# A change to a kernel

A Trainium2 kernel in raw Bass. Each change is traced through the code before it is run; then its result is given, and at the end why.

## The inputs

From the reference program:

~~~python
D_MODEL = 1024
BATCH = 1
SEQ = 1024
DEPTH = 1
SSM_HEADDIM = 64
SSM_HEADS = 16
SSM_INNER = SSM_HEADS * SSM_HEADDIM
SSM_GROUPS = 2
SSM_HPG = SSM_HEADS // SSM_GROUPS
SSM_STATE = 64
CONV_K = 4
CHUNK = 128
CONV_DIM = SSM_INNER + 2 * SSM_GROUPS * SSM_STATE
ATT_HEADS = 8
ATT_HEADDIM = 128
ATT_INNER = ATT_HEADS * ATT_HEADDIM
Q_BLOCK = 128
N_BRANCHES = 2
EPS = 1e-6
IN_SPLITS = (SSM_INNER, CONV_DIM, SSM_HEADS, ATT_INNER, ATT_INNER, ATT_INNER, ATT_INNER, ATT_HEADS, N_BRANCHES * D_MODEL)
IN_COLS = int(sum(IN_SPLITS))
CHUNK_2 = 64
D_MIX = D_MODEL
HEAD_DIM = 64
ATT_WIDTH = 3 * D_MIX // 8
ATT_HEADS_2 = ATT_WIDTH // HEAD_DIM
ATT_PAST_CHUNKS = 8
ATT_BAND = (ATT_PAST_CHUNKS + 1) * CHUNK_2
REL_CLIP = 128
ML_WIDTH = 3 * D_MIX // 8
ML_HEADS = ML_WIDTH // HEAD_DIM
CONV_WIDTH = 4
GLA_WIDTH = D_MIX - ATT_WIDTH - ML_WIDTH
GLA_HEADS = 4
GLA_DV = GLA_WIDTH // GLA_HEADS
GLA_DK = GLA_DV // 2
GLA_KW = GLA_HEADS * GLA_DK
GLA_RANK = 16
GLA_TAU = 16.0
def setup_inputs(seed=0):
    out = dict(first_inputs(seed))
    for name, value in second_inputs(seed + 1).items():
        if name != "x":
            out[name + "_2"] = value
    return out
def setup_inputs(seed=0):
    import zlib
    import numpy as np
    out = dict(_drawn_inputs(seed))
    spreads = {}
    factors = {'b_ada': 6.868,
     'norm_w': 3.819,
     'conv_b': 8.0,
     'd_skip': 129.427,
     'ssm_norm_w': 5.922,
     'b_gate': 21.34,
     'b_alpha_2': 4.986,
     'rel_bias_2': 8.0,
     'ml_norm_g_2': 3.247}
    for name, (base, spread) in spreads.items():
        noise = np.random.default_rng([zlib.crc32(name.encode()), seed]).standard_normal(out[name].shape)
        drawn = base * np.exp(spread * noise) if base else spread * noise
        out[name] = __import__('jax').numpy.asarray(drawn.astype(out[name].dtype))
    for name, factor in factors.items():
        out[name] = (out[name] * factor).astype(out[name].dtype)
    return out
~~~

## The kernel

This version passes the check below. Parts that the changes do not touch are left out, as marked.

~~~python
from contextlib import ExitStack
import concourse.bass as bass
from concourse import mybir
F32 = mybir.dt.float32
F32R = mybir.dt.float32r
ALU = mybir.AluOpType
ACT = mybir.ActivationFunctionType
AX = mybir.AxisListType
P = 128
T = 1024
D = 1024
KT = D // P
NT = T // P
HALF = 512
# ... lines 15 to 20 left out
CONV_K = 4
XBC_TILES = (SSM_HEADS * SSM_P + 2 * SSM_G * SSM_N) // P
# ... lines 23 to 30 left out
PAIRS = 3
# ... lines 32 to 51 left out
def _count(table, sizes):
    at = 0
    for name, rows in sizes:
        table[name] = (at, at + rows)
        at += rows
    return at
NVEC1 = _count(VEC1, [("b_ada", 24), ("norm_w", 8), ("conv_w", CONV_K * XBC_TILES), ("conv_b", XBC_TILES),
                      ("ssm_norm_w", 8), ("b_gate", 16), ("final_norm_w", 8), ("c", 8)])
NVEC2 = _count(VEC2, [("norm_g_2", 8), ("conv_w_2", CONV_K * 2 * PAIRS), ("b_alpha_2", 1), ("final_g_2", 8),
# ... lines 61 to 77 left out
def build(nc, io, out):
    ctx = ExitStack()
    with ctx:
# ... lines 81 to 87 left out
        big = KT * T * 4
        at_ha, at_ya = base, base + 2 * big
# ... lines 90 to 94 left out
        class Region:
            def __init__(self, at, end):
                self.at, self.end = at, end
            def __call__(self, name, shape, dt=F32):
                size = 4
                for s in shape[1:]:
                    size *= s
                t = nc.alloc_sbuf_tensor_at(name, shape, dt, offset=self.at)
                self.at += (size + 31) // 32 * 32
                assert self.at <= self.end, (name, self.at, self.end)
                return t
# ... lines 106 to 120 left out
        ident = cst("ident", [P, P])
        ones = cst("ones", [P, P])
        causal01 = cst("causal01", [P, P])
        vec1 = cst("vec1", [P, NVEC1])
        vec2 = cst("vec2", [P, NVEC2])
        ada = cst("ada", [P, 24])
        a1 = cst("a1", [P, 8])
        silu_c = cst("silu_c", [P, 8])
        dskip = cst("dskip", [P, 8])
        zero_col = cst("zero_col", [P, 1])
        eps_col = cst("eps_col", [P, 1])
# ... lines 132 to 141 left out
        acc = psum("acc", [P, 2, 2 * HALF])
        work = psum("work", [P, 4, HALF])
# ... lines 144 to 169 left out
        def end_stage(eng, i):
            eng.drain().then_inc(stage_done, 1)
        def begin_stage(eng, i):
            eng.wait_ge(stage_done, 4 * i)
        ticks = {}
        def wait_here(eng, s, value):
            eng.wait_ge(s, value)
            if eng not in ticks:
                ticks[eng] = sem(f"tick{len(ticks)}")
            eng.sem_inc(ticks[eng], 1)
        def load_w(sp, n, src, adv=0):
            if n >= 2:
                wait_here(sp, lo_done, n - 1 + 2 * adv)
            sp.dma_start(w_raw[:, n % 2, :, :], src).then_inc(w_loaded[n % 2], 16)
        def split_hi(act, n, adv=0):
# ... lines 185 to 187 left out
            act.activation(w_hi[:, n % 2, :, :], w_raw[:, n % 2, :, :], ACT.Copy).then_inc(hi_done, 1)
# ... lines 189 to 206 left out
        def project_part(pe, n, part, m, adv=0):
# ... lines 208 to 212 left out
            for k in range(kpart * KT // 2, (kpart + 1) * KT // 2):
                passes = [(w_hi, ha_hi), (w_hi, ha_lo), (w_lo, ha_hi)]
                for i, (w, x) in enumerate(passes):
                    mm = pe.matmul(acc[:, 0, half * HALF:(half + 1) * HALF], w[:, n % 2, k, :],
                                   x[:, k, half * HALF:(half + 1) * HALF],
# ... lines 218 to 220 left out
        def read_half(act, n, half, m, dst, adv=0):
# ... lines 222 to 225 left out
            s = slice(half * HALF, (half + 1) * HALF)
            return act.activation(dst[:, s], acc[:, 0, s], ACT.Copy).then_inc(fill_free, 1)
        def projected(eng, n, adv=0):
            eng.wait_ge(mm_done, n + 1 + 2 * adv)
# ... lines 230 to 232 left out
        class Norm:
# ... lines 234 to 239 left out
            def act(self, act, x, sq, root, beside=lambda f: None):
                for f in range(KT):
# ... lines 242 to 244 left out
                    act.activation(sq[:, f % 2, :], x[:, f, :], ACT.Square).then_inc(self.squared, 1)
                self.act_root(act, root)
            def act_root(self, act, root):
                act.wait_ge(self.summed, self.tiles + KT)
                act.activation(root[:, :], work[:, 0:2, :], ACT.Sqrt,
                               bias=eps_col[:, :], scale=1.0 / D).then_inc(self.rooted, 1)
            def pe(self, pe, sq_of):
                for f in range(KT):
                    pe.wait_ge(self.squared, self.tiles + f + 1)
                    for h in range(2):
                        mm = pe.matmul(work[:, h, :], ones[:, :], sq_of(f)[:, h * HALF:(h + 1) * HALF],
# ... lines 256 to 260 left out
        class Softplus:
# ... lines 262 to 265 left out
            def act(self, act, u, e, relu):
# ... lines 267 to 270 left out
                act.activation(e, e, ACT.Exp, scale=-1.0).then_inc(self.exped, 1)
# ... lines 272 to 281 left out
            def dve_series(self, dve, relu, s, s2, p):
                dve.tensor_scalar(p, s2, 1.0 / 15, None, ALU.mult)
                for c in (13, 11, 9, 7, 5, 3):
                    dve.drain()
                    dve.scalar_tensor_tensor(p, p, 1.0 / c, s2, ALU.add, ALU.mult)
                dve.drain()
                dve.scalar_tensor_tensor(p, p, 1.0, s, ALU.add, ALU.mult)
                dve.drain()
# ... lines 290 to 296 stand in the diff
        rows2 = ar("rows2", [P, P])
        ss0 = ar("ss0", [P, NT])
        root0 = ar("root0", [P, NT])
# ... lines 300 to 307 stand in the diff
        pair_loaded = [sem(f"pair_loaded{i}") for i in range(4)]
        vec_loaded, col_loaded = sem("vec_loaded"), sem("col_loaded")
        consts = sem("consts")
        vec_turned, vec_ready = sem("vec_turned"), sem("vec_ready")
        xt_turned = sem("xt_turned")
        xt_act, xt_dve = sem("xt_act"), sem("xt_dve")
        x_rooted, x_scaled, xn_turned = sem("x_rooted"), sem("x_scaled"), sem("xn_turned")
        xn_act, xn_dve = sem("xn_act"), sem("xn_dve")
        silu_c_done, ada_mul = sem("silu_c_done"), sem("ada_mul")
# ... lines 317 to 323 stand in the diff
                  ("ssm_norm_w", io["ssm_norm_w"]), ("b_gate", io["b_gate"]),
                  ("final_norm_w", io["final_norm_w"]), ("c", io["c"].rearrange("a d -> (a d)"))]
            v2 = [("norm_g_2", io["norm_g_2"].rearrange("a d -> (a d)")),
                  ("conv_w_2", io["conv_w_2"].rearrange("a j c -> (a j c)")),
                  ("b_alpha_2", io["b_alpha_2"].rearrange("a d -> (a d)")), ("final_g_2", io["final_g_2"]),
                  ("ml_norm_g_2", io["ml_norm_g_2"].rearrange("a d -> (a d)")),
                  ("gla_norm_g_2", io["gla_norm_g_2"].rearrange("a d -> (a d)"))]
            for rows, table, vs in ((rows1, VEC1, v1), (rows2, VEC2, v2)):
                for name, src in vs:
                    a, b = table[name]
                    yield rows[a:b, :], src.rearrange("(r p) -> r p", p=P)
        VECS = len(VEC1) + len(VEC2)
        def sp_0(sp):
# ... lines 337 to 354 stand in the diff
            sp.dma_start(sp_bias[0:SSM_HEADS, :], io["dt_bias"].rearrange("(h a) -> h a", a=1)).then_inc(col_loaded, 16)
            sp.dma_start(sp_bias[32:32 + FOX_HEADS, :], io["b_f"].rearrange("(h a) -> h a", a=1)).then_inc(col_loaded, 16)
            sp.dma_start(neg_a[:, :], io["a_log"].rearrange("(h a) -> h a", a=1)).then_inc(col_loaded, 16)
            bg = io["b_gates_2"].rearrange("a (h b) -> (a h) b", b=1)
            sp.dma_start(gate_bias2[0:ML_HEADS, :], bg[0:ML_HEADS, :]).then_inc(col_loaded, 16)
            sp.dma_start(gate_bias2[32:32 + ML_HEADS, :], bg[ML_HEADS:2 * ML_HEADS, :]).then_inc(col_loaded, 16)
            sp.dma_start(w_alpha[64:64 + GLA_RANK, :], io["w_alpha_2"].rearrange("a r k -> (a r) k")).then_inc(col_loaded, 16)
            for w in range(2):
# ... lines 363 to 412 stand in the diff
            act.activation(neg_a[:, :], neg_a[:, :], ACT.Copy, scale=-1.0)
# ... lines 414 to 420 stand in the diff
                act.activation(ha_hi[:, f, :], xn[:, f, :], ACT.Identity, scale=s, bias=b).then_inc(x_hi_done, 1)
                if f % 2 == 0:
                    if f >= 2:
                        act.wait_ge(x_lo_done, LO_SPLITS[0] + f)
                    act.activation(h_tile[:, 1, :], xn[:, f + 1, :], ACT.Identity, scale=a1[:, f + 1:f + 2],
# ... lines 426 to 478 stand in the diff
            for m in range(KT):
                mm = pe.matmul(out[:, m:m + 1], x[:, m * P:(m + 1) * P], ones[:, 0:1], start=True, stop=True)
            return mm
        def add_slice(dve, total, w, k):
            c = silu_c[:, k:k + 1]
            if k == 0:
                return dve.tensor_scalar(total, w, c, None, ALU.mult)
            dve.drain()
            return dve.scalar_tensor_tensor(total, w, c, total, ALU.mult, ALU.add)
        def dve_0(dve):
            def copy_xt(i):
                dve.wait_ge(xt_turned, 2 * i + 2)
# ... lines 491 to 523 stand in the diff
            dve.wait_ge(vec_ready, 1)
            dve.tensor_tensor(ada[:, 0:16], work[:, 2, 0:16], vec1[:, VEC1["b_ada"][0]:VEC1["b_ada"][0] + 16], ALU.add)
            dve.drain()
            dve.scalar_tensor_tensor(a1[:, :], ada[:, 8:16], 1.0, vec1[:, VEC1["norm_w"][0]:VEC1["norm_w"][1]],
                                     ALU.add, ALU.mult)
            dve.drain().then_inc(dve_steps, 1)
            for f in range(KT):
                if f % 2 == 0:
                    dve.tensor_scalar(h_tile[:, 0, :], xn[:, f, :], a1[:, f:f + 1], ada[:, f:f + 1], ALU.mult, ALU.add)
                else:
                    dve.wait_ge(slice_scaled, KT + f // 2 + 1)
# ... lines 535 to 541 left out
        def pool_0(pool):
            pool.memset(ident[:, :], 0.0)
            pool.memset(eps_col[:, :], EPS)
            pool.drain()
            pool.affine_select(out=ident[:, :], in_=ident[:, :], compare_op=ALU.not_equal, fill=1.0,
# ... lines 547 to 549 left out
            pool.memset(ones[:, :], 1.0)
# ... lines 551 to 560 left out
        ar = arena()
# ... lines 562 to 564 left out
        ya = Region(at_ya, at_ya + 20576)
# ... lines 566 to 569 left out
        ya = Region(at_ya + 20608, at_ya + big)
        sp1 = {k: ya(f"sp1_{k}", [P, NT * SPR]) for k in ("e", "relu", "s", "s2", "p")}
        sp1_u = Region(ya.at, at_ya + big)("sp1_u", [64, T])
# ... lines 573 to 581 left out
        def act_1(act):
# ... lines 583 to 585 left out
            for t in range(XBC_TILES):
# ... lines 587 to 590 left out
                act.activation(conv_in[:, b, 3:3 + T], acc[:, n % 2, :], ACT.Copy).then_inc(acc_free[n % 2], 1)
                if t == XBC_TILES - 1:
                    act.drain().then_inc(fill_free, 2)
                if t == U_TILE:
                    act.wait_ge(xn_turned, 2 * NT + 1)
# ... lines 596 to 599 left out
                    act.activation(sp1["e"][:, :], sp1["e"][:, :], ACT.Exp, scale=-1.0).then_inc(softplus1.exped, 1)
                act.wait_ge(conved, t + 3)
                act.activation(row(xbc, t), conv_out[:, b, :], ACT.Silu,
                               bias=dcol(vec1, VEC1, "conv_b", t)).then_inc(conv_silued, 1)
            end_stage(act, 1)
        def pe_1(pe):
            begin_stage(pe, 1)
            for t in range(XBC_TILES):
                project(pe, N_XBC + t, ha_hi, ha_lo)
                if t == U_TILE:
                    pe.wait_ge(softplus1.ready, 1)
                    for i in range(NT):
                        mm = pe.transpose(work[:, 0, i * SPR:(i + 1) * SPR], sp1_u[0:SPR, i * P:(i + 1) * P],
                                          ident[0:SPR, 0:SPR])
                    mm.then_inc(xn_turned, 1)
                if t == P_TILE:
                    pe.wait_ge(dve_steps, 3)
                    for i in range(NT):
                        mm = pe.transpose(work[0:SPR, 2 + i // 4, i % 4 * P:(i % 4 + 1) * P],
                                          sp1["p"][:, i * SPR:(i + 1) * SPR], ident[:, :])
                    mm.then_inc(xn_turned, 1)
                if t == TOK_TILE:
                    turn_tokens(pe)
                if t == GATE_TILE:
                    pe.wait_ge(dve_steps, 4)
                    sum_columns(pe, gate_sum, work[:, 2, 2 * KT:3 * KT]).then_inc(ada_mul, 1)
            end_stage(pe, 1)
        def conv_taps(dve, dst, src, tap):
            dve.tensor_scalar(dst, src(0), tap(0), None, ALU.mult)
            for j in range(1, CONV_K):
                dve.drain()
                last = dve.scalar_tensor_tensor(dst, src(j), tap(j), dst, ALU.mult, ALU.add)
            return last
        def dve_1(dve):
# ... lines 634 to 638 left out
            dve.tensor_scalar(sp1_u[:, :], acc[0:64, 0, :], sp_bias[:, :], sp_sign[:, :], ALU.add,
                              ALU.mult).then_inc(acc_free[0], 1)
            dve.drain().then_inc(softplus1.ready, 1)
            def conv(t):
# ... lines 643 to 646 left out
                conv_taps(dve, conv_out[:, b, :], lambda k: conv_in[:, b, k:k + T],
                          lambda k: vec1[:, VEC1["conv_w"][0] + k * XBC_TILES:][:, bass.ds(t, 1)]).then_inc(conved, 1)
            def softplus_sums():
                dve.wait_ge(xn_turned, 2 * NT + 2)
# ... lines 651 to 653 left out
                for c in range(NCHUNK):
                    s = slice(c * CHUNK, (c + 1) * CHUNK)
                    dve.tensor_tensor_scan(acs[:, s], a_dt[:, s], zero_col[0:SSM_HEADS, :].to_broadcast([SSM_HEADS, CHUNK]),
                                           0.0, ALU.add, ALU.add)
                f = slice(32, SPR)
# ... lines 659 to 662 left out
            for t in range(XBC_TILES):
                conv(t)
                if t == U_TILE:
                    softplus1.dve_ratio(dve, *(sp1[k][:, :] for k in ("e", "s", "s2")))
                if t == U_TILE + 1:
                    softplus1.dve_series(dve, *(sp1[k][:, :] for k in ("relu", "s", "s2", "p")))
                    dve.drain().then_inc(dve_steps, 1)
                    dve.tensor_copy(tok_all[:, :, 0, :], sp1["p"][:, :].rearrange("p (c r) -> p c r", r=SPR)[:, :, 0:SSM_HEADS])
                if t == P_TILE:
# ... lines 672 to 678 stand in the diff
            dve.wait_ge(ada_mul, 2)
            dve.tensor_tensor(ada[:, 16:24], work[:, 2, 16:24], vec1[:, VEC1["b_ada"][0] + 16:VEC1["b_ada"][1]], ALU.add)
            end_stage(dve, 1)
        def pool_1(pool):
            begin_stage(pool, 1)
            pool.wait_ge(xt_saved, 16)
# ... lines 685 to 692 left out
        ya = Region(at_ya, at_ya + 20576)
        decay = ya("decay", [P, 2, SSM_HEADS, CHUNK])
        state = ya("state", [P, HPG, SSM_P])
        ya = Region(at_ya + 20608, at_ya + big)
# ... lines 697 to 701 left out
        stash = Region(at_ya + big + 6 * T * 4, at_ya + 2 * big)("stash", [P, 2, T])
        ya = Region(at_ya + big, at_ya + big + 6 * T * 4)
# ... lines 704 to 714 left out
        cb_bank = [work[:, 3, 0:CHUNK], acc[:, 1, 0:CHUNK]]
# ... lines 716 to 719 left out
        def group(g):
            return slice(g * SSM_N, (g + 1) * SSM_N)
        def load_acs(pool, c):
            pool.dma_start(acs_bc[:, :, :], acs_scr[:, c * CHUNK:(c + 1) * CHUNK].partition_broadcast(P)).then_inc(acs_loaded, 16)
        def turn_tokens(pe):
            pe.wait_ge(sums_ready, 1)
            for c in range(NCHUNK):
                mm = pe.transpose(work[:, 3, c * SSM_HEADS:(c + 1) * SSM_HEADS],
                                  acs[0:SSM_HEADS, c * CHUNK:(c + 1) * CHUNK], ident[0:SSM_HEADS, 0:SSM_HEADS])
            mm.then_inc(tok_turned, 1)
        def sp_2(sp):
# ... lines 731 to 740 left out
            for i, scr in ((0, z_scr), (1, g_scr)):
                load_w(sp, N_GATT + i, cols(w_in, G_OFF + D + i * P))
# ... lines 743 to 754 left out
        def pe_2(pe):
            def fill(n, parts):
                for part in parts:
                    project_part(pe, n, part, n - N_Z)
# ... lines 759 to 805 left out
        def act_2(act):
# ... lines 807 to 814 left out
            def exp_decay(c):
# ... lines 816 to 820 left out
                act.activation(decay[:, c % 2, :, :], decay[:, c % 2, :, :], ACT.Exp, scale=-1.0).then_inc(decay_done, 1)
# ... lines 822 to 828 left out
            for c in range(NCHUNK):
                act.wait_ge(x_turned, c + 1)
                act.activation(b_tok[:, :], work[:, 2, 0:P], ACT.Copy).then_inc(b_ready, 1)
# ... lines 832 to 912 left out
        def sp_3(sp):
            for m in range(KT // 2):
# ... lines 915 to 919 left out
                for half in range(2):
                    sp.wait_ge(ga_ready, 2 * m + half + 1)
                    sp.dma_start(ga_scr[:, m, half * HALF:(half + 1) * HALF], ga_half[:, :]).then_inc(ga_saved, 16)
# ... lines 923 to 941 left out
        def act_3(act):
            begin_stage(act, 3)
            act.drain().then_inc(ga_saved, 16)
            for j in range(2):
# ... lines 946 to 949 left out
                def tile(b):
                    act.wait_ge(yz_done, 4 * j + b + 3)
                    act.activation(xbc[:, 4 * j + b, :], xbc[:, 4 * j + b, :], ACT.Square).then_inc(Norm.squared, 1)
                    act.activation(ya_hi[:, 4 * j + b, :], yw[:, b % 2, :], ACT.Copy).then_inc(x_hi_done, 1)
# ... lines 954 to 1001 left out
        ar = Region(at_arena + 8 * T * 4, arena_end)
        root4 = ar("root4", [P, T])
        rstd4 = ar("rstd4", [P, T])
        ar = arena()
# ... lines 1006 to 1026 left out
        def act_4(act):
            begin_stage(act, 4)
            norm4.act_root(act, root4)
            def sigmoid(j, b):
                act.wait_ge(g_loaded4[b], 16 * j + 16)
                act.activation(gate4[:, b, :], gate4[:, b, :], ACT.Sigmoid,
                               bias=dcol(vec1, VEC1, "b_gate", 2 * j + b)).then_inc(g_sigmoid, 1)
# ... lines 1034 to 1041 left out
        def dve_4(dve):
# ... lines 1043 to 1047 left out
            def mix(j, b):
# ... lines 1049 to 1054 left out
                dve.tensor_tensor(mix4[:, b, :], acc[:, n % 2, :], gate4[:, b, :], ALU.mult).then_inc(acc_free[n % 2], 1)
# ... lines 1056 to 1078 left out
        ar = arena()
# ... lines 1080 to 1197 left out
        def act_5(act):
            begin_stage(act, 5)
            for i in range(4):
# ... lines 1201 to 1203 left out
                act.activation(next_tiles[i][:, :], acc[:, n % 2, :], ACT.Copy).then_inc(acc_free[n % 2], 1)
                act.drain().then_inc(nxt_ready, 1)
            def head(h, last=False):
                def exps(t):
                    act.wait_ge(max_done, NT * h + t + 1)
                    w = (t + 1) * P
                    act.activation(prob[:, t % 2, 0:w], prob[:, t % 2, 0:w], ACT.Exp, bias=neg_max[:, t % 2:t % 2 + 1],
                                   accum_out=row_sum[:, t % 2:t % 2 + 1]).then_inc(exp_done, 1)
# ... lines 1212 to 1217 left out
                act.activation(v_tok[:, :, :], work[:, 2:4, :], ACT.Copy).then_inc(v_ready, 1)
# ... lines 1219 to 1222 left out
                for t in range(NT):
# ... lines 1224 to 1227 left out
                    for c, a, b in fox_chunks(t):
                        act.wait_ge(p_turned, FC * h + c + 1)
                        act.activation(prob_t[:, t % 2, a:b, :], work[:, 2 + c % 2, 0:(b - a) * P], ACT.Copy).then_inc(p_copied, 1)
# ... lines 1231 to 1234 left out
                act.activation(row(ya_hi, h), y_head[:, :], ACT.Copy).then_inc(x_hi_done, 1)
# ... lines 1236 to 1241 left out
        def dve_5(dve):
# ... lines 1243 to 1246 left out
            def head(h):
# ... lines 1248 to 1265 left out
                def gate(half):
                    dve.wait_ge(pv_done, NT * h + 4 * half + 4)
                    s = slice(half * HALF, (half + 1) * HALF)
                    dve.tensor_tensor(y_head[:, s], acc[:, 1, s], silu_za[:, s], ALU.mult).then_inc(y_gated, 1)
# ... lines 1270 to 1289 left out
        ar = arena()
# ... lines 1291 to 1307 left out
        def act_6(act):
            begin_stage(act, 6)
            with act.Fori(0, 4) as j:
                for b in range(2):
                    split_hi(act, N_MIX2 + b + 1, adv=j)
                    act.wait_ge(g_loaded6[b], 16 * j + 16)
                    act.activation(gate6[:, b, :], gate6[:, b, :], ACT.Sigmoid,
                                   bias=vec1[:, VEC1["b_gate"][0] + 8:VEC1["b_gate"][1]][:, bass.ds(2 * j + b, 1)]
                                   ).then_inc(gate6_done, 1)
                    act.wait_ge(gate6_used, 2 * j + b + 3)
                    act.activation(row(ha_hi, 2 * j + b), row(merged, 2 * j + b), ACT.Copy).then_inc(x_hi_done, 1)
            end_stage(act, 6)
        def dve_6(dve):
            begin_stage(dve, 6)
            dve.drain().then_inc(gate6_used, 2)
            with dve.Fori(0, 4) as j:
                for b in range(2):
# ... lines 1325 to 1328 left out
                    dve.tensor_tensor(gate6[:, b, :], acc[:, n % 2, :], gate6[:, b, :], ALU.mult).then_inc(acc_free[n % 2], 1)
# ... lines 1330 to 1348 left out
        ar = Region(at_arena + big, arena_end)
        xt_tile = ar("xt_tile", [P, 2, T])
        ar = arena()
# ... lines 1352 to 1364 left out
        def pe_7(pe):
# ... lines 1366 to 1371 left out
            pe.wait_ge(dve_steps, 5)
# ... lines 1373 to 1378 left out
        def act_7(act):
# ... lines 1380 to 1395 left out
            for i, (root, bank, eps) in enumerate(((root89, 2, eps2_col), (root8, 0, eps_col))):
                act.wait_ge(norm7.summed, norm7.tiles + i + 1)
                act.activation(root[:, :], work[:, bank:bank + 2, :], ACT.Sqrt, bias=eps[:, :],
                               scale=1.0 / D).then_inc(norm7.rooted, 1)
            end_stage(act, 7)
        def dve_7(dve):
# ... lines 1402 to 1418 left out
            dve.drain().then_inc(dve_steps, 1)
# ... lines 1420 to 1429 left out
        ar = Region(at_rest8, arena_end)
# ... lines 1431 to 1446 left out
        def act_8(act):
            begin_stage(act, 8)
            for f in range(KT):
                act.wait_ge(h2_done, f + 1)
                act.activation(ha_hi[:, f, :], h2_tile[:, f % 2, :], ACT.Copy).then_inc(x_hi_done, 1)
# ... lines 1452 to 1483 left out
        ar = Region(at_arena2, arena_end)
# ... lines 1485 to 1489 left out
        ar = Region(at_ya, at_ya + big)
# ... lines 1491 to 1504 left out
        def act_9(act):
            begin_stage(act, 9)
            def silu_gate(n, i):
# ... lines 1508 to 1510 left out
                act.activation(y2[:, i, :], acc[:, n % 2, :], ACT.Silu).then_inc(acc_free[n % 2], 1)
# ... lines 1512 to 1524 left out
            act.activation(em9[:, :], m9[:, :], ACT.Exp, scale=-1.0).then_inc(em_ready, 1)
            projected(act, N_GG)
            act.activation(y2[:, 6, :], acc[:, N_GG % 2, :], ACT.Silu).then_inc(acc_free[N_GG % 2], 1)
# ... lines 1528 to 1531 left out
            for i in range(4):
# ... lines 1533 to 1535 left out
                act.activation(nxt_t[:, i, :], acc[:, n % 2, :], ACT.Copy).then_inc(acc_free[n % 2], 1)
# ... lines 1537 to 1632 left out
        ar = Region(at_arena2, arena_end)
# ... lines 1634 to 1639 left out
        ar = Region(at_ya, at_ya + big)
# ... lines 1641 to 1733 left out
        def act_10(act):
            begin_stage(act, 10)
            with act.Fori(0, PAIRS) as p:
                def exps(u):
                    act.wait_ge(max_done, U5 + BU * p + u + 1)
                    w = band_tiles(u) * P
                    act.activation(band_p[:, u % 4, 0:w], band_p[:, u % 4, 0:w], ACT.Exp, bias=band_max[:, u:u + 1],
                                   accum_out=band_sum[:, u:u + 1]).then_inc(exp_done, 1)
# ... lines 1742 to 1746 left out
                act.activation(bv_tok[:, :, :], work[:, 2:4, :], ACT.Copy).then_inc(v_ready, 1)
                act.wait_ge(taken, V5 + p + 1)
                exps(0)
                for u in range(BU):
# ... lines 1751 to 1754 left out
                    for c, a, b in band_chunks(u):
                        act.wait_ge(p_turned, C5 + BC * p + c + 1)
                        act.activation(band_pt[:, u % 2, a:b, :], work[:, 2 + c % 2, 0:(b - a) * P], ACT.Copy).then_inc(p_copied, 1)
# ... lines 1758 to 1795 left out
        ar = Region(at_arena2, arena_end)
# ... lines 1797 to 1805 left out
        ar = Region(at_ya, at_ya + big)
# ... lines 1807 to 1814 left out
        ar = Region(at_arena2 + 20 * T + 512, arena_end)
# ... lines 1816 to 1830 left out
        def pt_row(r, jb):
            if r:
                return ml_pt1[jb][:, :, :].rearrange("p a b -> p (a b)")
            at = jb * NT - jb * (jb - 1) // 2
# ... lines 1835 to 1920 left out
        def act_11(act):
            begin_stage(act, 11)
            with act.Fori(0, PAIRS) as p:
# ... lines 1924 to 1926 left out
                def exps(jb):
                    for r in range(2):
                        if r and jb == ROW_IN_SO:
                            act.wait_ge(pt_masked, BU * p + 1)
                        act.activation(pt_row(r, jb), a_bc[:, r, jb * P:], ACT.Exp,
                                       bias=B_tok[:, jb, :][:, bass.ds(2 * p + r, 1)]).then_inc(d_done, 1)
# ... lines 1933 to 1935 left out
                act.activation(mv_tok[:, :, 0:HD], work[:, 2:4, :].rearrange("p a (b d) -> p (a b) d", d=HD),
                               ACT.Copy).then_inc(v_ready, 1)
                for i, dst in enumerate((mq_t, mk_t)):
                    act.wait_ge(ml_conved, 2 * p + i + 1)
                    act.activation(dst[:, :], ml_conv[:, i, :], ACT.Silu).then_inc(mqk_ready, 1)
# ... lines 1941 to 1958 left out
                act.activation(root11[:, :], ss11[:, :], ACT.Sqrt, bias=eps_col[:, :], scale=1.0 / HD).then_inc(root_ready, 1)
# ... lines 1960 to 2014 left out
        ar = Region(at_arena2, arena_end)
# ... lines 2016 to 2057 left out
        N_TAIL = N_OUT2 + KT
# ... lines 2059 to 2108 left out
        def pe_12(pe):
            begin_stage(pe, 12)
            pe.wait_ge(nxt_ready, NXT_READY)
            for c in range(NCHUNK):
                for i in range(2):
                    at = c * 2 + i
# ... lines 2115 to 2130 left out
            def turn_keys(c):
# ... lines 2132 to 2135 left out
                pe.transpose(work[:, 3, 0:P], k_dec[:, b, :], ident[:, :]).then_inc(kdec_turned, 1)
# ... lines 2137 to 2182 left out
        def act_12(act):
            begin_stage(act, 12)
            act.drain().then_inc(go_copied, 2)
            for k in range(K_EARLY):
                act.activation(y2_hi[k], y2[:, k, :], ACT.Copy).then_inc(x_hi_done, 1)
            act.wait_ge(v_turned, V11 + 1)
            act.activation(gv_tok[:, :, :], work[:, :, :], ACT.Copy).then_inc(v_ready, 1)
            def split_early(n):
                act.wait_ge(w_loaded[n % 2], 16 * (n // 2 + 1))
                act.wait_ge(mm_done, n - 1)
                act.activation(early(w_hi, n), early(w_raw, n), ACT.Copy).then_inc(hi_done, 1)
            split_early(N_OUT2 + 1)
            act.activation(gq_t[:, :], nxt_t[:, 0, :], ACT.Copy, scale=float(GLA_DK) ** -0.5).then_inc(decays_ready, 1)
# ... lines 2196 to 2198 left out
            def copy_keys(c):
                act.wait_ge(kdec_turned, c + 1)
                act.activation(k_tok[:, c % 2, :], work[:, 3, 0:P], ACT.Copy).then_inc(ktok_ready, 1)
            def copy_outputs(c):
# ... lines 2203 to 2206 left out
                act.activation(o_sq[:, c % 2, :], work[:, c % 2, 0:GLA_HEADS * GLA_DV], ACT.Square).then_inc(go_copied, 1)
# ... lines 2208 to 2227 left out
            act.activation(root12[:, :], ss12[:, :], ACT.Sqrt, bias=eps_col[:, :], scale=1.0 / GLA_DV).then_inc(root_ready, 1)
            split_hi(act, N_TAIL)
            for k in range(K_EARLY, KT):
                act.wait_ge(y2_ready, k - K_EARLY + 1)
                act.activation(y2_hi[k], y2[:, k, :], ACT.Copy).then_inc(x_hi_done, 1)
# ... lines 2233 to 2235 left out
        def dve_12(dve):
# ... lines 2237 to 2248 left out
            def add_partial(f, h):
# ... lines 2250 to 2258 left out
                dve.tensor_tensor(x, acc[:, 1, half_of(h)], x, ALU.add).then_inc(part_free, 1)
# ... lines 2260 to 2365 left out
        def sp_13(sp):
            dst = out.rearrange("a (t p) d -> p (a t) d", p=P)
            for i in range(NT):
                sp.wait_ge(out_ready, i + 1)
                sp.dma_start(dst[:, i, :], out_tok[:, i, :]).then_inc(stored, 16)
# ... lines 2371 to 2375 left out
        def pe_13(pe):
            def finish(t, h, f):
# ... lines 2378 to 2383 left out
                for k in range(2):
                    if t == 0:
                        pe.wait_ge(x_lo_done, LO_SPLITS[13] + K_EARLY + k + 1)
                    n, at = (N_TAIL + j) % 2, k * (KT // 2) + i
# ... lines 2388 to 2406 left out
        def act_13(act):
            begin_stage(act, 13)
            for i in range(NT):
# ... lines 2410 to 2412 left out
                act.activation(root14[:, i:i + 1], ss14[:, i:i + 1], ACT.Sqrt, bias=eps_col[:, :], scale=1.0 / D).then_inc(root_ready, 1)
            end_stage(act, 13)
        def dve_13(dve):
            begin_stage(dve, 13)
            def add_tail(t):
# ... lines 2418 to 2420 left out
                dve.tensor_tensor(x, accf[:, t % 4 * HALF:(t % 4 + 1) * HALF], x, ALU.add).then_inc(part_free, 1)
# ... lines 2422 to 2532 left out
~~~

## The check

Each version is built for the chip and then run in the instruction-level simulator with its race detector on. The run must end, and the outputs must be finite and agree with the reference within bounds. A version can fail by a data race, a semaphore race, a deadlock, NaN or inf, wrong values, a read of memory that it has not written, or a refusal by the build. The simulator fills memory that was never written with NaN and refuses most reads of bytes that still belong to an earlier tile. The race detector takes semaphore waits and drains, with what follows from them, as order. Queue order serves between TensorE's matmuls and transposes, except in the row-tile case below; on another engine it does not order a compute instruction's write after an earlier compute instruction's read, whatever the distance. It also counts as data races, when nothing orders them, two engines on one PSUM bank and 32-partition quadrant, reads included; two matmuls from different row tiles of one tiling mode into one bank and quadrant; and two Pool instructions in which different Q7 cores both read or both write the same 16 partitions, the cores being counted from each operand's start partition. A wait on an engine's compute instruction covers its earlier compute instructions. Most reads of SBUF or PSUM bytes last written under another tensor's name are refused, padding included.

## Change 1, to the kernel above

~~~diff
--- before.py
+++ after.py
@@ -290,7 +290,6 @@
                 dve.scalar_tensor_tensor(p, p, 2.0, relu, ALU.mult, ALU.add)
         ar = arena()
         x_tok = ar("x_tok", [P, NT, D])
-        x_sq0 = ar("x_sq0", [P, 2, D])
         scale_sum = ar("scale_sum", [P, D])
         shift_row = ar("shift_row", [P, D])
         rows1 = ar("rows1", [P, P])
@@ -300,8 +299,9 @@
         rstd0 = ar("rstd0", [P, NT])
         h_tile = arena()("h_tile", [P, 2, T])
         xt = Region(at_ya, at_ya + big)("xt", [P, KT, T])
-        ADA_RING = 4
-        w_ada = Region(at_ha, at_ha + big)("w_ada", [P, ADA_RING, 2 * D])
+        x_norm = Region(at_ya, at_ya + big)("x_norm", [P, NT, D])
+        w_scale = Region(at_ha, at_ha + big)("w_scale", [P, KT, D])
+        w_shift = Region(at_ya + big, at_ya + 2 * big)("w_shift", [P, KT, D])
         xn = Region(at_ha + big, at_ya)("xn", [P, KT, T])
         w_ada_g = Region(at_ya + big, at_ya + 2 * big)("w_ada_g", [P, KT, D])
         gate_sum = w_ada_g[:, 0, :]
@@ -317,7 +317,12 @@
         slice_scaled, shift_added = sem("slice_scaled"), sem("shift_added")
         dve_steps = sem("dve_steps")
         xt_saved = sem("xt_saved")
-        QUAD = NT // 2
+        SCALE, SHIFT = 0, 1
+        ADA_ORDER = ([(SCALE, 0), (SCALE, 1)] + [e for k in range(KT - 2) for e in ((SHIFT, k), (SCALE, k + 2))]
+                     + [(SHIFT, KT - 2), (SHIFT, KT - 1)])
+        def ada_landed(eng, part, k):
+            j = ADA_ORDER.index((part, k)) // 2
+            eng.wait_ge(pair_loaded[j % 4], 32 + 32 * (j // 4 + 1))
         def vec_sources():
             v1 = [("b_ada", io["b_ada"]), ("norm_w", io["norm_w"]),
                   ("conv_w", io["conv_w"].rearrange("j c -> (j c)")), ("conv_b", io["conv_b"]),
@@ -337,18 +342,17 @@
             x = io["x"].rearrange("a (t p) d -> p (a t) d", p=P)
             for i in range(NT):
                 sp.dma_start(x_tok[:, i, :], x[:, i, :]).then_inc(pair_loaded[i // 2], 16)
-            for dst, src in vec_sources():
-                sp.dma_start(dst, src).then_inc(vec_loaded, 16)
             wa = io["w_ada"].rearrange("(k p) c -> p k c", p=P)
-            def load_ada(k):
-                if k >= ADA_RING and k % 2 == 0:
-                    sp.wait_ge(slice_scaled, k - ADA_RING + 2)
-                    sp.wait_ge(shift_added, k - ADA_RING + 2)
-                if k % 2 == 0:
-                    sp.wait_ge(pair_loaded[k // 2], 32)
-                sp.dma_start(w_ada[:, k % ADA_RING, :], wa[:, k, 0:2 * D]).then_inc(pair_loaded[k // 2], 16)
-            for k in range(ADA_RING):
-                load_ada(k)
+            def load_ada(j):
+                part, k = ADA_ORDER[j]
+                if j % 2 == 0:
+                    sp.wait_ge(pair_loaded[j // 2 % 4], 32 * (j // 8 + 1))
+                if part == SCALE:
+                    sp.dma_start(w_scale[:, k, :], wa[:, k, D:2 * D]).then_inc(pair_loaded[j // 2 % 4], 16)
+                else:
+                    sp.dma_start(w_shift[:, k, :], wa[:, k, 0:D]).then_inc(pair_loaded[j // 2 % 4], 16)
+            for j in range(8):
+                load_ada(j)
             sp.dma_start(w_raw[:, 0, :, 0:32], cols(w_in, DT_OFF, 32)).then_inc(w_loaded[0], 16)
             sp.dma_start(w_raw[:, 0, :, 32:P], cols(w_in, F_OFF, P - 32)).then_inc(w_part, 16)
             sp.wait_ge(consts, 1)
@@ -363,50 +367,59 @@
                 ds = io["d_skip"].rearrange("(t w) -> w t", w=2)[w, :]
                 sp.dma_start(dskip[64 * w:64 * w + 64, :], ds.partition_broadcast(64),
                              allow_slow_non_contiguous=True).then_inc(col_loaded, 16)
-            for k in range(ADA_RING, KT):
-                load_ada(k)
+            for j in range(8, 2 * KT):
+                load_ada(j)
             load_w(sp, N_XBC, cols(w_in, XBC_OFF))
-            sp.wait_ge(xt_act, NT)
-            sp.wait_ge(xt_dve, NT)
+            sp.wait_ge(xt_act, XT_ACT)
+            sp.wait_ge(xt_dve, XT_DVE)
             sp.dma_start(xt_scr, xt[:, :, :]).then_inc(xt_saved, 16)
             load_w(sp, N_XBC + 1, cols(w_in, XBC_OFF + P))
+            sp.wait_ge(shift_added, KT)
             for k in range(KT):
                 if k % 2 == 0:
-                    sp.wait_ge(pair_loaded[k // 2], 64)
+                    sp.wait_ge(pair_loaded[k // 2], 96)
                 sp.dma_start(w_ada_g[:, k, :], wa[:, k, 2 * D:3 * D]).then_inc(pair_loaded[k // 2], 16)
+        XT_DVE = NT // 2
+        XT_ACT = 2 * NT - XT_DVE
+        def xt_copied(eng, i, g):
+            if g and i < XT_DVE:
+                eng.wait_ge(xt_dve, i + 1)
+            else:
+                eng.wait_ge(xt_act, i + 1 + g + max(i - XT_DVE, 0))
         def act_0(act):
             def square(i):
-                if i % 2 == 0:
-                    act.drain()
                 act.wait_ge(pair_loaded[i // 2], 32)
-                act.activation(x_sq0[:, i % 2, :], x_tok[:, i, :], ACT.Square, accum_out=ss0[:, i:i + 1])
-            def copy_xt(i):
-                act.wait_ge(xt_turned, 2 * i + 1)
-                act.activation(xt[:, 0:4, i * P:(i + 1) * P], acc[:, i % 2, 0:HALF], ACT.Copy).then_inc(xt_act, 1)
+                act.activation(x_norm[:, i, :], x_tok[:, i, :], ACT.Square, accum_out=ss0[:, i:i + 1])
+            def roots(q):
+                act.drain()
+                s = slice(2 * q, 2 * q + 2)
+                act.activation(root0[:, s], ss0[:, s], ACT.Sqrt, bias=eps_col[:, :], scale=1.0 / D).then_inc(x_rooted, 1)
             def copy_xn(i):
                 act.wait_ge(xn_turned, 2 * i + 1)
                 act.activation(xn[:, 0:4, i * P:(i + 1) * P], work[:, 2 * (i % 2), :], ACT.Copy).then_inc(xn_act, 1)
-            def roots(q):
-                act.drain()
-                s = slice(q * QUAD, (q + 1) * QUAD)
-                act.activation(root0[:, s], ss0[:, s], ACT.Sqrt, bias=eps_col[:, :], scale=1.0 / D).then_inc(x_rooted, 1)
+            def copy_xt(i, g):
+                act.wait_ge(xt_turned, 2 * i + g + 1)
+                act.activation(xt[:, 4 * g:4 * g + 4, i * P:(i + 1) * P], acc[:, i % 2, g * HALF:(g + 1) * HALF],
+                               ACT.Copy).then_inc(xt_act, 1)
+            for dst, src in vec_sources():
+                act.dma_start(dst, src).then_inc(vec_loaded, 16)
             act.wait_ge(consts, 1)
-            for i in range(QUAD):
-                square(i)
-                copy_xt(i)
-            roots(0)
-            for i in range(QUAD, NT):
-                square(i)
-                copy_xt(i)
-                copy_xn(i - QUAD)
-            roots(1)
+            for q in range(NT // 2):
+                square(2 * q)
+                square(2 * q + 1)
+                roots(q)
+                if q:
+                    copy_xn(2 * q - 2)
             act.wait_ge(vec_turned, 1)
-            act.activation(vec1[:, :], acc[:, 0, 0:NVEC1], ACT.Copy)
-            act.activation(vec2[:, :], acc[:, 0, HALF:HALF + NVEC2], ACT.Copy).then_inc(vec_ready, 1)
+            act.activation(vec1[:, :], acc[:, 1, 0:NVEC1], ACT.Copy)
+            act.activation(vec2[:, :], acc[:, 1, HALF:HALF + NVEC2], ACT.Copy).then_inc(vec_ready, 1)
             act.drain()
             act.activation(silu_c[:, :], vec1[:, VEC1["c"][0]:VEC1["c"][1]], ACT.Silu).then_inc(silu_c_done, 1)
-            for i in range(QUAD, NT):
-                copy_xn(i)
+            copy_xn(NT - 2)
+            copy_xn(NT - 1)
+            for i in range(NT):
+                for g in range(1 if i < XT_DVE else 2):
+                    copy_xt(i, g)
             act.wait_ge(col_loaded, 16 * 8)
             act.activation(neg_a[:, :], neg_a[:, :], ACT.Exp)
             act.drain()
@@ -414,7 +427,9 @@
             act.wait_ge(w_part, 16)
             split_hi(act, N_SMALL1)
             act.wait_ge(shift_added, KT)
-            act.activation(shift_row[0:1, :], acc[0:1, 1, :], ACT.Copy).then_inc(silu_c_done, 1)
+            for h in range(2):
+                at = SHIFT_AT[h]
+                act.activation(shift_row[at, h * HALF:(h + 1) * HALF], work[at, h, :], ACT.Copy).then_inc(silu_c_done, 1)
             act.wait_ge(dve_steps, 2)
             for f in range(KT):
                 s, b = a1[:, f:f + 1], ada[:, f:f + 1]
@@ -426,53 +441,68 @@
                                    bias=ada[:, f + 1:f + 2]).then_inc(slice_scaled, 1)
             split_hi(act, N_XBC)
             end_stage(act, 0)
+        SHIFT_AT = (slice(0, 1), slice(64, 65))
+        XN_ON_ACT = {(i, 0) for i in range(0, NT, 2)} | {(NT - 1, 0)}
+        def xn_counts():
+            done, table = {True: 0, False: 0}, []
+            for i in range(NT):
+                row_of = []
+                for g in range(2):
+                    on_act = (i, g) in XN_ON_ACT
+                    done[on_act] += 1
+                    row_of.append(done[on_act])
+                table.append(row_of)
+            return table, done[True], done[False]
+        XN_FREE, XN_ACT, XN_DVE = xn_counts()
         def pe_0(pe):
-            def turn_raw(i):
-                pe.wait_ge(pair_loaded[i // 2], 32)
+            def turn_normed(i):
+                pe.wait_ge(x_scaled, i + 1)
                 for g in range(2):
                     if i >= 2:
-                        pe.wait_ge(xt_dve if g else xt_act, i - 1)
+                        pe.wait_ge(xn_act if (i - 2, g) in XN_ON_ACT else xn_dve, XN_FREE[i - 2][g])
+                    for f in range(4):
+                        mm = pe.transpose(work[:, 2 * (i % 2) + g, f * P:(f + 1) * P],
+                                          x_norm[:, i, (4 * g + f) * P:(4 * g + f + 1) * P], ident[:, :])
+                    mm.then_inc(xn_turned, 1)
+            def turn_raw(i):
+                for g in range(2):
+                    if i >= 2:
+                        xt_copied(pe, i - 2, g)
                     for f in range(4):
                         mm = pe.transpose(acc[:, i % 2, g * HALF + f * P:g * HALF + (f + 1) * P],
                                           x_tok[:, i, (4 * g + f) * P:(4 * g + f + 1) * P], ident[:, :])
                     mm.then_inc(xt_turned, 1)
-            def turn_normed(i):
-                pe.wait_ge(x_scaled, i + 1)
-                for g in range(2):
-                    if i >= 2:
-                        pe.wait_ge(xn_dve if g else xn_act, i - 1)
-                    for f in range(4):
-                        mm = pe.transpose(work[:, 2 * (i % 2) + g, f * P:(f + 1) * P],
-                                          x_tok[:, i, (4 * g + f) * P:(4 * g + f + 1) * P], ident[:, :])
-                    mm.then_inc(xn_turned, 1)
+            def add_shift(k):
+                ada_landed(pe, SHIFT, k)
+                for h in range(2):
+                    mm = pe.matmul(work[SHIFT_AT[h], h, :], silu_c[:, k:k + 1], w_shift[:, k, h * HALF:(h + 1) * HALF],
+                                   start=(k == 0), stop=(k == KT - 1))
+                mm.then_inc(shift_added, 1)
             pe.wait_ge(consts, 1)
+            pe.wait_ge(vec_loaded, 16 * VECS)
+            pe.transpose(acc[:, 1, 0:NVEC1], rows1[0:NVEC1, :], ident[0:NVEC1, 0:NVEC1])
+            pe.transpose(acc[:, 1, HALF:HALF + NVEC2], rows2[0:NVEC2, :], ident[0:NVEC2, 0:NVEC2]).then_inc(vec_turned, 1)
             for i in range(NT):
-                turn_raw(i)
-                if i >= QUAD:
-                    turn_normed(i - QUAD)
-            pe.wait_ge(vec_loaded, 16 * VECS)
-            pe.wait_ge(xt_act, NT - 1)
-            pe.wait_ge(xt_dve, NT - 1)
-            pe.transpose(acc[:, 0, 0:NVEC1], rows1[0:NVEC1, :], ident[0:NVEC1, 0:NVEC1])
-            pe.transpose(acc[:, 0, HALF:HALF + NVEC2], rows2[0:NVEC2, :], ident[0:NVEC2, 0:NVEC2]).then_inc(vec_turned, 1)
-            for i in range(QUAD, NT):
                 turn_normed(i)
-            pe.wait_ge(xt_act, NT)
-            pe.wait_ge(xt_dve, NT)
             pe.wait_ge(silu_c_done, 1)
-            for k in range(KT):
-                pe.wait_ge(pair_loaded[k // 2], 64)
-                for h in range(2):
-                    mm = pe.matmul(acc[0:1, 1, h * HALF:(h + 1) * HALF], silu_c[:, k:k + 1],
-                                   w_ada[:, k % ADA_RING, h * HALF:(h + 1) * HALF], start=(k == 0), stop=(k == KT - 1))
-                mm.then_inc(shift_added, 1)
-            pe.wait_ge(xn_act, NT)
-            pe.wait_ge(xn_dve, NT)
-            pe.wait_ge(silu_c_done, 2)
+            pe.wait_ge(xn_act, XN_ACT)
+            pe.wait_ge(xn_dve, XN_DVE)
+            for k in range(KT - 1):
+                turn_raw(k)
+                add_shift(k)
+            turn_raw(KT - 1)
+            pe.wait_ge(dve_steps, 1)
+            sum_columns(pe, scale_sum, work[:, 2, KT:2 * KT])
+            add_shift(KT - 1)
             for m in range(KT):
-                pe.matmul(work[:, 2, m:m + 1], shift_row[0:1, m * P:(m + 1) * P], ones[0:1, 0:1], start=True, stop=True)
-            pe.wait_ge(dve_steps, 1)
-            sum_columns(pe, scale_sum, work[:, 2, KT:2 * KT]).then_inc(ada_mul, 1)
+                h = m // 4
+                if m % 4 == 0:
+                    pe.wait_ge(silu_c_done, 2 + h)
+                mm = pe.matmul(work[:, 2, m:m + 1], shift_row[SHIFT_AT[h], m * P:(m + 1) * P], ones[SHIFT_AT[h], 0:1],
+                               start=True, stop=True)
+            mm.then_inc(ada_mul, 1)
+            xt_copied(pe, NT - 2, 0)
+            xt_copied(pe, NT - 2, 1)
             project(pe, N_SMALL1, ha_hi, ha_lo, after=LO_SPLITS[0])
             end_stage(pe, 0)
         def sum_columns(pe, x, out):
@@ -491,33 +521,33 @@
                 dve.tensor_copy(xt[:, 4:8, i * P:(i + 1) * P],
                                 acc[:, i % 2, HALF:2 * HALF].rearrange("p (f t) -> p f t", f=4)).then_inc(xt_dve, 1)
             def copy_xn(i):
-                dve.wait_ge(xn_turned, 2 * i + 2)
-                dve.tensor_copy(xn[:, 4:8, i * P:(i + 1) * P],
-                                work[:, 2 * (i % 2) + 1, :].rearrange("p (f t) -> p f t", f=4)).then_inc(xn_dve, 1)
+                for g in range(2):
+                    if (i, g) not in XN_ON_ACT:
+                        dve.wait_ge(xn_turned, 2 * i + g + 1)
+                        dve.tensor_copy(xn[:, 4 * g:4 * g + 4, i * P:(i + 1) * P],
+                                        work[:, 2 * (i % 2) + g, :].rearrange("p (f t) -> p f t", f=4)).then_inc(xn_dve, 1)
             def scale(i):
-                dve.tensor_scalar(x_tok[:, i, :], x_tok[:, i, :], rstd0[:, i:i + 1], None, ALU.mult).then_inc(x_scaled, 1)
+                dve.tensor_scalar(x_norm[:, i, :], x_tok[:, i, :], rstd0[:, i:i + 1], None, ALU.mult).then_inc(x_scaled, 1)
             def roots(q):
-                s = slice(q * QUAD, (q + 1) * QUAD)
+                s = slice(2 * q, 2 * q + 2)
                 dve.wait_ge(x_rooted, q + 1)
                 dve.reciprocal(rstd0[:, s], root0[:, s])
                 dve.drain()
-            for i in range(QUAD):
-                copy_xt(i)
-            roots(0)
-            for i in range(QUAD):
-                scale(i)
-            for i in range(QUAD, NT):
-                copy_xt(i)
-                copy_xn(i - QUAD)
-            roots(1)
-            for i in range(QUAD, NT):
-                scale(i)
-            for i in range(QUAD, NT):
-                copy_xn(i)
+            for q in range(NT // 2):
+                roots(q)
+                scale(2 * q)
+                scale(2 * q + 1)
+                if q:
+                    copy_xn(2 * q - 2)
+                    copy_xn(2 * q - 1)
+            copy_xn(NT - 2)
+            copy_xn(NT - 1)
             dve.wait_ge(silu_c_done, 1)
             for k in range(KT):
-                dve.wait_ge(pair_loaded[k // 2], 64)
-                add_slice(dve, scale_sum[:, :], w_ada[:, k % ADA_RING, D:2 * D], k).then_inc(slice_scaled, 1)
+                ada_landed(dve, SCALE, k)
+                add_slice(dve, scale_sum[:, :], w_scale[:, k, :], k).then_inc(slice_scaled, 1)
+                if k >= KT - 1 - XT_DVE and k < KT - 1:
+                    copy_xt(k - (KT - 1 - XT_DVE))
             dve.drain().then_inc(dve_steps, 1)
             split_lo(dve, N_SMALL1)
             dve.wait_ge(ada_mul, 1)
@@ -672,7 +702,7 @@
                     softplus_sums()
                 for _ in range(GATE_SLICES.get(t, 0)):
                     k = next(slices)
-                    dve.wait_ge(pair_loaded[k // 2], 96)
+                    dve.wait_ge(pair_loaded[k // 2], 128)
                     add_slice(dve, gate_sum, w_ada_g[:, k, :], k)
                     if k == KT - 1:
                         dve.drain().then_inc(dve_steps, 1)
~~~

### Trace

1. Hunks in the diff's order.
- x_sq0 goes, so the arena shrinks.
- w_ada becomes w_scale (at_ha) and w_shift (at_ya+big, the bytes of w_ada_g). x_norm is added at at_ya (the bytes of xt).
- QUAD goes; ADA_ORDER and ada_landed arrive, with new pair_loaded values.
- SP: the vector loads leave, load_ada is indexed by j, and the waits on xt_act, xt_dve, shift_added and pair_loaded change.
- ACT: vector DMAs, squares into x_norm, four roots, vec copies from acc[:,1], most xt copies, and two shift_row copies.
- PE: normed turns come first, then raw turns mixed with shift matmuls into work[0:1,0] and work[64:65,1], then the turn of shift_row into work[:,2].
- DVE: the xn copies are shared out by XN_ON_ACT, and four xt copies sit inside the scale sum.
- dve_1: the pair_loaded wait goes from 96 to 128.

2. Does pair_loaded count right? Each of the four semaphores gets 32 from x. The ada loads j=0..15 go to semaphore j//2%4, so semaphore 0 gets j=0,1 (to 64) and j=8,9 (to 96). `sp.wait_ge(pair_loaded[j // 2 % 4], 32 * (j // 8 + 1))` waits 32 for j=0 and 64 for j=8, so no load's increments mix with an earlier pair's. ada_landed for (SHIFT,0), index 2, gives pair 1 and value 64. For (SHIFT,7), index 15, it gives pair 7, semaphore 3, value 96. The gate loads wait 96 and end at 128, which dve_1 awaits. The counts agree.

3. Are the shared bytes ordered? The squares write x_norm; `act.drain()` precedes the Sqrt that raises x_rooted, and DVE's scale(2q) waits x_rooted q+1 before overwriting. PE reads x_norm after x_scaled i+1. The xt writes over the same bytes wait on xt_turned, which PE raises only after all eight turn_normed; waiting on a PE instruction covers its earlier ones. PE's read of x_tok without pair_loaded follows from square's wait, x_rooted and x_scaled. w_ada_g overwrites w_shift after `sp.wait_ge(shift_added, KT)`, when PE has read every slice. w_scale is read by DVE alone, and ha_hi is written after dve_steps 2. h_tile lies over x_tok[:,0:2]; its writers come after ada_mul, which follows every raw turn. These accesses are all ordered.

4. Do the xn counts match? XN_ON_ACT is (0,0),(2,0),(4,0),(6,0),(7,0). ACT calls copy_xn on 0, 2 and 4 in the loop, then 6 and 7, five in all. DVE copies the other eleven in i,g order. turn_normed(2) waits xn_act 1 and xn_dve 1; turn_normed(3) waits xn_dve 2 and 3; turn_normed(7) waits for (5,0) and (5,1). ACT's roots never wait on DVE copies, and DVE's copies for q come after its scales, so q=1, 2 and 3 proceed without a cycle.

5. The xt counts: XT_DVE=4, XT_ACT=12. ACT does (0..3,0) as 1..4, then (4,0)=5, (4,1)=6, (5,0)=7. The formula for (5,0) gives 5+1+0+1=7, and for (7,1) it gives 7+1+1+3=12. DVE copies i=0..3 at k=3..6. turn_raw(2) waits DVE's first copy, which needs only SCALE slices 0..3 and xt_turned 2. SP loads those without any wait on PE. turn_raw(7) waits for (5,g) on ACT. No cycle forms. Before project into acc[:,0], xt_copied(6,0) and (6,1) wait 9 and 10 on xt_act.

6. The vectors: PE transposes into acc[:,1], ACT copies them out, and silu_c_done 1 follows a drain. PE waits on it before any raw turn, so turn_raw(1) does not meet ACT in those banks. The DMAs from the ACT queue are plain copies, and PE waits for the full 16*VECS.

7. The shift matmuls: K=128, M=1, out at work[0:1,0,:] and work[64:65,1,:]. These are column tiles 0 and 64, in separate banks, and the Trainium skill's TensorE page allows an output start of 64. The eight-step group in each bank meets no other write: the raw turns go to acc, and sum_columns goes to work bank 2. The earlier readers of work 0..3 are covered by xn_act 5 and xn_dve 11. ACT reads the sums after shift_added 8.

8. The turn of shift_row: `mm = pe.matmul(work[:, 2, m:m + 1], shift_row[SHIFT_AT[h], m * P:(m + 1) * P], ones[SHIFT_AT[h], 0:1], ...)`. For m=0..3 the operands are on partition 0:1, so K=1 in row tile 0. For m=4..7 they are on partition 64:65, so K=1 in row tile 64. The TensorE page of the Trainium skill takes the row of the tile from where lhsT and rhs start in SBUF. All eight outputs are 128 partitions in columns 0..7 of work bank 2, hence the same bank and all four quadrants. The shapes agree in K and M, so the tiling mode is the same.

9. Does anything order m=3 before m=4? At m=4 PE runs `pe.wait_ge(silu_c_done, 3)`. That increment is ACT's second shift_row copy, which depends on shift_added 8 and on ACT's first copy, not on the matmuls m=0..3. ACT may have raised it before m=0 issued. No drain or PE semaphore stands between them. TensorE queue order does not serve across row tiles; the PSUM page says different row tiles may not access one bank at the same time and that software must synchronise them. So the writes of m=0..3 and m=4..7 are unordered in one bank and quadrant. The previous form used partition 0 alone for all m, so it held one row tile.

10. The rest: `ada_mul` rises on m=7 only, after sum_columns; DVE reads work[:,2,0:16] afterwards. That wait would not mend the conflict inside the loop. sum_columns uses K=128, another tiling mode, and is not counted in the finding.

11. Weighing: the semaphore values, byte reuse and progress close. The one fault is that row tiles 0 and 64 write work bank 2 with nothing between them. It follows from the program's order on every schedule. The values would probably come out right, so the forecast is a data race reported in stage 0 at the turn of shift_row. The remaining doubt is whether the detector takes one-row matmuls as 32-row tiles.

Verdict before the run: it fails with a data race (chance of passing: 10 in 100).

### Result

The version failed with a data race.

~~~text
PsumBankConflict: PSUM bank conflict (core 0): PE WRITE(work) and the earlier PE WRITE(work) both use PSUM bank 6, partitions 0-31, and nothing orders them: the earlier instruction is PE instruction #158 and engine PE is only synchronized with PE instructions through #154. PSUM collision: two Tensor Engine matmuls from different row tiles (stationary operands at SBUF partitions 0 and 64, tiling mode 32x128) write the same PSUM bank quadrant (partitions 0-127 and 0-127) without ordering. The PE array runs different row tiles of one tiling mode concurrently; on trn2 this is NRT error 1004 (PSUM_COLLISION) at 4 or more fp32 columns per matmul and silently wrong sums at 1-2 columns.
Prior Instruction I-2658 :  PE Matmult out=[dt.float32@work_set+1027:[[2048, 128], [1, 1]]] in=[dt.float32@ones_57_set:[[128, 1], [1, 1]], dt.float32@shift_row_75_set+384:[[1024, 1], [1, 128]]] start_tensor_calc=True stop_tensor_calc=True tile_size=(32, 128) tile_position=(0, 0) 
Current Instruction I-2660 :  PE Matmult wait:S[silu_c_done]>=3 out=[dt.float32@work_set+1028:[[2048, 128], [1, 1]]] in=[dt.float32@ones_57_set+8192:[[128, 1], [1, 1]], dt.float32@shift_row_75_set+66048:[[1024, 1], [1, 128]]] start_tensor_calc=True stop_tensor_calc=True tile_size=(32, 128) tile_position=(64, 0) 
~~~

## Trying a fix

Steps 8 and 9 found this: instructions I-2658 (m=3, tile_position (0, 0)) and I-2660 (m=4, (64, 0)) write bank 6, which is work bank 2. silu_c_done>=3 covers PE only through #154, not #158. A PE completion order is needed between the two row tiles.

~~~diff
--- before.py
+++ after.py
@@ -499,4 +499,5 @@
                 if m % 4 == 0:
                     pe.wait_ge(silu_c_done, 2 + h)
+                    pe.drain()
                 mm = pe.matmul(work[:, 2, m:m + 1], shift_row[SHIFT_AT[h], m * P:(m + 1) * P], ones[SHIFT_AT[h], 0:1],
                                start=True, stop=True)
~~~

The drain at m=4 completes m=0..3 before row tile 64 writes work bank 2; the one at m=0 only adds order after sum_columns and the last shift matmuls. No semaphore count, address or wait cycle changes, and both shift sums keep their column tiles. The remaining risks are that a bare PE drain is not credited as order, or that a later fault in the reordered stage 0 was hidden by this report. Chance of passing: 84 in 100.

The patched version passed the check.

The run confirms that the bare PE drain counts as order and that no later fault was hidden; the patched version was not run on a chip. The patch cures the fault at m=4, giving up any overlap of the two row tiles. The drain at m=0 is surplus. The forecast says it "only adds order after sum_columns and the last shift matmuls", but `silu_c_done` 2 already follows `shift_added` 8, which covers both.

## Why change 1 failed

The rule stands in the check and on the Trainium skill's PSUM page: matmuls from different row tiles of one tiling mode may not write one PSUM bank and quadrant unordered. Before the change every operand of this turn started at partition 0, so all eight matmuls shared one row tile and queue order served.

A chip can be harmed: the PSUM page measured silently wrong sums at 1-2 fp32 columns per matmul, and each matmul here writes one. A chip run of this kernel: not run.

The trace in hindsight. Steps 8 and 9 decided it, naming the pair m=3 and m=4 and the wait that orders neither. Step 11 does not hold for a chip in "The values would probably come out right", which the runs did not test: for one-column matmuls from different row tiles the PSUM page and the message give silently wrong sums on a chip. The recounted semaphore values in steps 2, 4 and 5 hold: 64 and 96 for the ada pairs, 5 and 11 xn copies, 7 and 12 for xt. Step 11's open doubt, whether one-row matmuls count as 32-row tiles, is settled by `tile_size=(32, 128)`. No second fault showed: the patched version passed.

To carry over. When a change moves small matmul operands to another start partition, check whether matmuls from different row tiles of one tiling mode now write one PSUM bank and quadrant, and whether a drain, or a wait that depends on the earlier matmul, stands between them.
